# A change to a kernel

A Trainium2 kernel in raw Bass. Each change is traced through the code before it is run; then its result is given, and at the end why.

## The inputs

From the reference program:

~~~python
D_MODEL = 1024
BATCH = 1
SEQ = 512
DEPTH = 1
DEC_BATCH = 1
DEC_SEQ = 64
PAST_LEN = 512
CHUNK = 64
N_META = 16
EPS = 1e-6
ATT_HEADS = 8
ATT_KV_HEADS = 4
ATT_HEAD_DIM = 64
ATT_GROUP = ATT_HEADS // ATT_KV_HEADS
ATT_WIDTH = ATT_HEADS * ATT_HEAD_DIM
ATT_KV_WIDTH = ATT_KV_HEADS * ATT_HEAD_DIM
Q_BLOCK = 128
FORGET_BIAS_INIT = 3.0
HG_HEADS = 4
HG_KEY_DIM = 128
HG_VAL_DIM = 128
HG_KEY_WIDTH = HG_HEADS * HG_KEY_DIM
HG_VAL_WIDTH = HG_HEADS * HG_VAL_DIM
MIX_WIDTH = ATT_WIDTH + HG_VAL_WIDTH
IN_SPLITS = (ATT_WIDTH, ATT_KV_WIDTH, ATT_KV_WIDTH, ATT_HEADS,
             HG_KEY_WIDTH, HG_KEY_WIDTH, HG_VAL_WIDTH, HG_VAL_WIDTH)
IN_OFFSETS = tuple(int(o) for o in np.cumsum((0,) + IN_SPLITS))
IN_WIDTH = IN_OFFSETS[-1]
PEER_HEADS = 8
PEER_N_KEYS = 128
PEER_N_EXPERTS = PEER_N_KEYS * PEER_N_KEYS
PEER_TOPK = 16
PEER_HALF = 128
PEER_QUERY_DIM = 2 * PEER_HALF
PEER_TOKEN_BLOCK = 256
kernel_name = "fox_hgrn2_peer_streaming_step"
def setup_inputs(seed: int = 0) -> dict:
    key = jax.random.key(seed)
    ks = jax.random.split(key, 19)
    f32 = jnp.float32
    def nrm(k, shape, scale):
        return jax.random.normal(k, shape, f32) * scale
    return {
        "x_prompt": nrm(ks[0], (BATCH, SEQ, D_MODEL), 1.0),
        "x_sample": nrm(ks[1], (DEC_BATCH, DEC_SEQ, D_MODEL), 1.0),
        "cache_k": nrm(ks[2], (DEPTH, DEC_BATCH, PAST_LEN, ATT_KV_HEADS, ATT_HEAD_DIM), 1.0),
        "cache_v": nrm(ks[3], (DEPTH, DEC_BATCH, PAST_LEN, ATT_KV_HEADS, ATT_HEAD_DIM), 1.0),
        "cache_logf": jax.nn.log_sigmoid(FORGET_BIAS_INIT + nrm(ks[4], (DEPTH, DEC_BATCH, PAST_LEN, ATT_HEADS), 1.0)),
        "state_hgrn": nrm(ks[5], (DEPTH, DEC_BATCH, HG_HEADS, HG_KEY_DIM, HG_VAL_DIM), 0.5),
        "meta_tokens": nrm(ks[6], (N_META, D_MODEL), 1.0),
        "w_in": nrm(ks[7], (DEPTH, D_MODEL, IN_WIDTH), D_MODEL ** -0.5),
        "b_forget": FORGET_BIAS_INIT + nrm(ks[8], (DEPTH, ATT_HEADS), 0.1),
        "hg_lb_logits": nrm(ks[9], (DEPTH + 1, HG_KEY_WIDTH), 0.5),
        "hg_norm_gain": 1.0 + nrm(ks[10], (DEPTH, HG_VAL_WIDTH), 0.02),
        "w_out": nrm(ks[11], (DEPTH, MIX_WIDTH, D_MODEL), MIX_WIDTH ** -0.5),
        "norm1_gain": 1.0 + nrm(ks[12], (DEPTH, D_MODEL), 0.02),
        "norm2_gain": 1.0 + nrm(ks[13], (DEPTH, D_MODEL), 0.02),
        "peer_w_query": nrm(ks[14], (DEPTH, D_MODEL, PEER_HEADS * PEER_QUERY_DIM), D_MODEL ** -0.5),
        "peer_sub_keys": nrm(ks[15], (DEPTH, PEER_HEADS, 2, PEER_N_KEYS, PEER_HALF), PEER_HALF ** -0.5),
        "peer_expert_u": nrm(ks[16], (DEPTH, PEER_N_EXPERTS, D_MODEL), D_MODEL ** -0.5),
        "peer_expert_v": nrm(ks[17], (DEPTH, PEER_N_EXPERTS, D_MODEL), PEER_HEADS ** -0.5),
        "final_norm_gain": 1.0 + nrm(ks[18], (D_MODEL,), 0.02),
    }
def setup_inputs(seed=0):
    import zlib
    import numpy as np
    out = dict(_drawn_inputs(seed))
    spreads = {}
    factors = {'cache_logf': 10.075, 'hg_norm_gain': 3.152, 'final_norm_gain': 8.407, 'norm2_gain': 3.485}
    for name, (base, spread) in spreads.items():
        noise = np.random.default_rng([zlib.crc32(name.encode()), seed]).standard_normal(out[name].shape)
        drawn = base * np.exp(spread * noise) if base else spread * noise
        out[name] = __import__('jax').numpy.asarray(drawn.astype(out[name].dtype))
    for name, factor in factors.items():
        out[name] = (out[name] * factor).astype(out[name].dtype)
    return out
~~~

## The kernel

This version passes the check below. Parts that the changes do not touch are left out, as marked.

~~~python
from contextlib import ExitStack
import concourse.bass as bass
from concourse import mybir
F32 = mybir.dt.float32
I32 = mybir.dt.int32
U32 = mybir.dt.uint32
ALU = mybir.AluOpType
ACT = mybir.ActivationFunctionType
AX_X = mybir.AxisListType.X
P = 128
D = 1024
DC = D // P
EPS = 1e-6
N_META = 16
N_SAMPLE = 64
SEQ = 512
PAST = 512
TILES = 1 + SEQ // P
HEADS = 8
KV_HEADS = 4
KV_W = 256
HD = 64
HG = 4
HK = 128
HW = HG * HK
IN_W = 3080
FG0 = 1024
GROUP_COLS = [0, 512, 1032, 1544, 2056, 2568]
G_Q, G_KV, G_HQ, G_HF, G_HI, G_HGATE = range(6)
FIRST_ORDER = [G_HQ, G_HF, G_HI, G_HGATE, G_Q, G_KV]
LATER_ORDER = [G_HQ, G_HF, G_HGATE, G_KV, G_Q, G_HI]
# ... lines 32 to 36 left out
SLOTS = PH * TOPK
GROUP = 16
S_GROUPS = SLOTS // 2 // GROUP
T_GROUPS = SLOTS // GROUP
GROUPS = S_GROUPS + (TILES - 1) * T_GROUPS
RING = 17
RING_D = 8
STRIP, QUAD = 32, 4
TABLES = 3
PARTS = TILES - 2
WO_RING = 5
LEVELS = [64, 32, 16, 8, 4, 2, 1]
NL = len(LEVELS)
# ... lines 50 to 62 left out
META0 = 64
# ... lines 64 to 66 left out
C_ID, C_FOLD, C_TRI, C_TRIS, C_MASK, C_IOTA = 0, 128, 256, 384, 512, 640
C_LEV = C_IOTA + TOPK
def build(nc, x_prompt, x_sample, cache_kt, cache_v, cache_logf, state_hgrn, meta_tokens, w_in,
# ... lines 70 to 73 left out
    with ExitStack() as ctx:
        def sb(name, shape, dt=F32):
            return ctx.enter_context(nc.sbuf_tensor(name, shape, dt))
        def sem(name):
            return ctx.enter_context(nc.semaphore(name))
        PA, PB, PC, PD = [ctx.enter_context(nc.psum_tensor(n, [P, D], F32)) for n in ("PA", "PB", "PC", "PD")]
# ... lines 80 to 94 left out
        ident = consts[:, C_ID:C_ID + P]
# ... lines 96 to 101 left out
        h2 = sb("h2", [P, D])
        rows = sb("rows", [P, D])
        rows_t = sb("rows_t", [P, D])
        w1 = sb("w1", [P, 2048])
        w2 = sb("w2", [P, 2048])
# ... lines 107 to 120 left out
        lev = sb("lev", [P, TILES * D])
# ... lines 122 to 155 left out
        staged_act, staged_dve, stored, dve_step, act_step = (sem(n) for n in (
            "staged_act", "staged_dve", "stored", "dve_step", "act_step"))
# ... lines 158 to 161 left out
        sc_done, sc_max, p_done, pt_done, pt_evac, o_done, att_done = (sem(n) for n in (
# ... lines 163 to 165 left out
        gram_done, at_ready, ho_done, ho_evac, st_done, st_new, mix_ready = (sem(n) for n in (
            "gram_done", "at_ready", "ho_done", "ho_evac", "st_done", "st_new", "mix_ready"))
        mixt_done, mixt_evac, x1_ready, h2_ready, x1_saved, h2t_done, h2t_evac = (sem(n) for n in (
# ... lines 169 to 173 left out
        v_free, vdiag_done, y_part_ready, y_part_saved = (sem(n) for n in (
            "v_free", "vdiag_done", "y_part_ready", "y_part_saved"))
        b_in, u_free, gelu_done, wgt_done = (sem(n) for n in (
            "b_in", "u_free", "gelu_done", "wgt_done"))
        mask_hgain_in, masks_ready, h2_copied, h2_doubled, wo_used = (sem(n) for n in (
# ... lines 179 to 192 left out
        def problems(t):
# ... lines 194 to 196 left out
            return [(0, N_SAMPLE, k_sample, SAMPLE_KEYS, past + [(PAST, N_SAMPLE)]),
                    (META0, N_META, k_prompt, N_META, [(0, N_META)])]
        def value_rows(t, q0, block, n, g):
            cols = slice(HD * g, HD * (g + 1))
            if t or q0 == META0:
                return v_pr[0:n, block, cols]
            if block < PAST // P:
                return rows_t[:, KV_W * block + HD * g:KV_W * block + HD * (g + 1)]
            return act[0:n, SV + HD * g:SV + HD * (g + 1)]
        def sums_in_of(t):
            return 4 + (1 + t if t else 0)
        def heads_before(t):
            return HEADS * sum(len(problems(i)) for i in range(t))
# ... lines 210 to 216 stand in the diff
        for place, n in ITEM_PLACES:
            item_plan[place] = list(range(n_items, n_items + n))
            sigmoid_plan[place] = last_items
# ... lines 220 to 227 left out
        def w_group(n):
            first = GROUP_COLS[(FIRST_ORDER + LATER_ORDER)[n]]
# ... lines 230 to 232 left out
        def columns_of(t):
            first = (S_GROUPS + T_GROUPS * (t - 1)) * GROUP
            return range(first, first + SLOTS) if t else range(SLOTS // 2)
# ... lines 236 to 240 left out
        def blocks_of(t):
            for c in range(strips_of(t)):
                for q in range(P // STRIP):
                    row, col = (c * STRIP, q * STRIP) if t else (q // 2 * N_SAMPLE + c * STRIP, q % 2 * STRIP)
# ... lines 245 to 273 left out
        for t in range(1, TILES + 1):
            for place in [place for place, _ in DOT_PLACES + NEXT_PLACES] + ["end", "last", "rest"]:
                of_keys, of_values = dots_at.get((t, place), ()), values_at.get((t, place), ())
                quads = len(of_values) // QUAD
                for i in range(max(1, quads)):
                    for k in of_keys[len(of_keys) * i // max(1, quads):len(of_keys) * (i + 1) // max(1, quads)]:
                        u_place[k] = len(order)
                        order.append((t, k, None))
# ... lines 282 to 287 stand in the diff
            return ap.rearrange("p (a two m) -> p a two m", two=2, m=m)
        block = ctx.enter_context(nc.Block())
        @block.sync
        def _(sp):
            sp.dma_start(gain_1, norm1_gain[0].partition_broadcast(P)).then_inc(gain_in, 16)
            sp.wait_ge(x_clear, 1)
            sp.dma_start(xt[0:N_SAMPLE, :], x_sample[0]).then_inc(x_in, 16)
            sp.dma_start(xt[META0:META1, :], meta_tokens).then_inc(x_in, 16)
# ... lines 296 to 308 left out
            for par in range(2):
                sp.dma_start(k_sample[0:HD, par:HEADS:2, 0:PAST], cache_kt).then_inc(past_in, 16)
# ... lines 311 to 318 left out
            sp.dma_start(w1[:, 0:(NL + 1) * P], constants[:, C_LEV:C_LEV + (NL + 1) * P]).then_inc(mask_hgain_in, 16)
# ... lines 320 to 324 left out
            sp.dma_start(v_pr[0:N_META, 0, :], act[META0:META1, SV:SV + KV_W]).then_inc(past_in, 16)
            sp.wait_ge(staged_dve, 4)
            for of_sample, of_prompt, at, n in ((new_k_sample, new_k_prompt, SK, KV_W),
                                                (new_v_sample, new_v_prompt, SV, KV_W),
                                                (new_logf_sample, new_logf_prompt, SLF, HEADS)):
                sp.dma_start(of_sample, act[0:N_SAMPLE, at:at + n]).then_inc(first_stored, 16)
                sp.dma_start(of_prompt[0:N_META], act[META0:META1, at:at + n]).then_inc(first_stored, 16)
# ... lines 332 to 337 left out
            for row, n0, first, n in ((k_sample[96:97], 0, 0, SAMPLE_KEYS), (q_sums, 0, PAST, N_SAMPLE),
                                      (k_prompt[96:97], 0, SAMPLE_KEYS, N_META), (q_sums, META0, SAMPLE_KEYS, N_META)):
                sp.dma_start(row[:, :, n0:n0 + n], sums_dram[:, first:first + n].unsqueeze(0)).then_inc(sums_in, 16)
# ... lines 341 to 343 left out
            sp.dma_start(k_prompt[96:97, :, N_META:PROMPT_KEYS], sums_dram[:, meta:meta + SEQ].unsqueeze(0)).then_inc(sums_in, 16)
            for t in range(TILES):
                if t:
                    sp.wait_ge(sc_done, heads_before(t))
                    first = meta + P * (t - 1)
                    sp.dma_start(q_sums, sums_dram[:, first:first + P].unsqueeze(0)).then_inc(sums_in, 16)
# ... lines 350 to 354 left out
                sp.wait_ge(at_ready, HG * (t + 1))
                if t:
                    sp.dma_start(xm, x_prompt[0, (t - 1) * P:t * P, :]).then_inc(x2_in, 16)
                else:
                    sp.dma_start(xm[0:N_SAMPLE, :], x_sample[0]).then_inc(x2_in, 16)
                    sp.dma_start(xm[META0:META1, :], meta_tokens).then_inc(x2_in, 16)
                def load_w_out(c):
                    slot, src = c % WO_RING, w_out[0] if c < DC else peer_w_query[0, :, D:2 * D]
                    sp.dma_start(w_out_sb[:, slot, :], src[c % DC * P:(c % DC + 1) * P, :]).then_inc(wo_in[slot], 16)
                sp.wait_ge(ho_done, HG * (t + 1))
# ... lines 365 to 375 left out
                if t == 0:
                    sp.wait_ge(st_new, 1)
                    sp.dma_start(new_state_sample.rearrange("h k v -> k h v"),
                                 state[:, 1, :].rearrange("p (h v) -> p h v", h=HG)).then_inc(state_saved, 16)
                if t > 1:
                    sp.wait_ge(y_part_ready, t - 1)
# ... lines 382 to 393 stand in the diff
            sp.wait_ge(h2_copied, TILES)
            sp.dma_start(rows[:, :], final_norm_gain.partition_broadcast(P)).then_inc(gain_in, 16)
# ... lines 396 to 399 left out
            sp.wait_ge(y_part_saved, 16 * PARTS)
            sp.wait_ge(sc_done, heads_before(TILES))
            sp.dma_start(y_part, y_dram.rearrange("t p n -> p t n")).then_inc(y_part_in, 16)
            for t in range(TILES):
# ... lines 404 to 406 left out
                else:
                    sp.dma_start(y_sample[0], x1_all[0:N_SAMPLE, 0:D]).then_inc(y_saved, 16)
# ... lines 409 to 411 left out
        def _(pool):
# ... lines 413 to 422 left out
            for buf, first, end, value in ((qa, 64, P, 0.0), (lev, 64, P, 0.0), (k_pr, 64, P, 0.0), (qa, 96, 97, -1.0),
                                           (lev, 64, 65, 1.0), (k_pr, 64, 65, 1.0), (state[:, 0, :], 0, P, 0.0)):
                pool.memset(buf[first:end, :], value).then_inc(cleared, 1)
# ... lines 426 to 428 left out
            def link(ins):
                steps[0] += 1
                ins.then_inc(pool_step, 1)
                pool.wait_ge(pool_step, steps[0])
            def store(at, src, n=512):
                pool.dma_start(staged.rearrange("t p n -> p t n")[:, :, at:at + n], src).then_inc(stored, 16)
            def to_prompt(out, src):
                pool.dma_start(out[N_META:N_META + SEQ].rearrange("(t p) n -> p t n", p=P), src).then_inc(stored, 16)
# ... lines 437 to 449 left out
            for g, group in enumerate(LATER_ORDER):
# ... lines 451 to 457 left out
                if group == G_HQ:
                    pool.tensor_tensor(buf_a, buf_a, buf_b, ALU.mult).then_inc(later_done, 1)
                    pool.wait_ge(later_done, 1)
                    pool.dma_start(staged.rearrange("t p n -> p t n")[:, :, SHQ:SHQ + 512], buf_a).then_inc(hq_stored, 16)
                elif group == G_HF:
# ... lines 463 to 465 left out
                    pool.tensor_scalar(buf_d, buf_c, -1.0, 1.0, ALU.mult, ALU.add).then_inc(later_hf, 1)
                    pool.wait_ge(later_hf, 1)
                    store(SHK, buf_d)
                elif group == G_HGATE:
                    pool.tensor_tensor(buf_e, buf_e, buf_f, ALU.mult).then_inc(later_done, 1)
# ... lines 471 to 491 left out
            def slot_free(i):
# ... lines 493 to 495 left out
                if k is not None:
                    pool.wait_ge(u_free, k + 1)
# ... lines 498 to 510 left out
        def _(eng):
            steps = [0]
            def link(ins):
                steps[0] += 1
                ins.then_inc(act_step, 1)
                eng.wait_ge(act_step, steps[0])
# ... lines 517 to 524 left out
            eng.activation(h2[:, :], PA[:, :], ACT.Copy).then_inc(ht_evac, 1)
# ... lines 526 to 531 left out
            def later_evac_of(t):
                eng.wait_ge(later_turned, t + 1)
                eng.activation(xt_all[:, t, :], PA[:, :], ACT.Copy).then_inc(later_evac, 1)
            eng.wait_ge(proj_done, 1)
            eng.activation(w2[:, 0:512], PC[:, 0:512], ACT.Exp, scale=-1.0).then_inc(e_done, 1)
            eng.wait_ge(proj_done, 2)
            eng.activation(w2[:, 512:1024], PC[:, 512:1024], ACT.Exp, scale=-1.0).then_inc(e_done, 1)
            eng.wait_ge(proj_done, 3)
            eng.activation(act[:, SHI:SHI + 512], PD[:, 0:512], ACT.Copy).then_inc(staged_act, 1)
            later_evac_of(0)
            eng.wait_ge(proj_done, 4)
            eng.activation(w2[:, 1024:1536], PD[:, 512:1024], ACT.Exp, scale=-1.0).then_inc(e_done, 1)
            eng.wait_ge(f_ready, 1)
            eng.activation(act[:, SHL:SHL + 512], w2[:, 512:1024], ACT.Ln).then_inc(staged_act, 1)
            later_evac_of(1)
            eng.wait_ge(proj_done, 5)
            eng.activation(act[:, SQ:SQ + 512], PB[:, 0:512], ACT.Copy).then_inc(staged_act, 1)
            later_evac_of(2)
            eng.wait_ge(proj_done, 6)
            eng.activation(act[:, SK:SK + 512], PB[:, 512:1024], ACT.Copy).then_inc(staged_act, 1)
            later_evac_of(3)
            def item_evacs(t, place):
                if t:
                    return
                for n in item_plan[place]:
                    eng.wait_ge(item_done, n + 1)
                    psum = PD[:, 512 * (n % 2):512 * (n % 2) + 512]
                    if n == 0:
                        eng.activation(later_u, psum[:, 0:LATER * HEADS].rearrange("p (t n) -> p t n", n=HEADS),
                                       ACT.Copy).then_inc(item_evac, 1)
# ... lines 562 to 584 left out
            def strip_weights(t):
                eng.wait_ge(wgt_done, t + 1)
                first = columns_of(t)[0]
# ... lines 588 to 605 left out
            def gelu(t):
                cols = columns_of(t)
                eng.wait_ge(u_free, cols[-1] + 1)
                eng.activation(dots_all[:, cols[0]:cols[-1] + 1], dots_all[:, cols[0]:cols[-1] + 1],
                               ACT.Gelu).then_inc(gelu_done, 1)
            for t in range(TILES):
# ... lines 612 to 614 left out
                eng.activation(qa[0:HD, :], PA[0:HD, :], ACT.Copy, scale=SCALE).then_inc(q_ready, 1)
# ... lines 616 to 619 left out
                def exponentials(a, q, h):
                    _, m, _, n, _ = q
                    eng.wait_ge(sc_max, a + 1)
                    if a >= 2:
# ... lines 624 to 650 stand in the diff
                        item_evacs(t, ("head", "meta")[n_q] + str(h))
                    turned(a + HEADS - 1, q)
                    a += HEADS
                eng.wait_ge(hg_in, t + 1)
                eng.activation(w1[:, 0:D], PA[:, :], ACT.Copy).then_inc(hg_in_evac, 1)
                eng.activation(w1[:, D:D + HW], PB[:, 0:HW], ACT.Copy).then_inc(hg_in_evac, 1)
# ... lines 657 to 659 left out
                exps = lev[:, first_level(t) * HW:(NL + 2) * HW]
                eng.activation(exps, exps, ACT.Exp).then_inc(lev_exp, 1)
                eng.wait_ge(ke_done, t + 1)
                eng.activation(w2[:, 0:HW], PB[:, HW:2 * HW], ACT.Copy).then_inc(ke_evac, 1)
                for place in ("masks", "gram1", "gram2"):
                    diagonals(t, place)
                    item_evacs(t, place)
                if t:
# ... lines 668 to 676 stand in the diff
                eng.wait_ge(mixt_done, t + 1)
                eng.activation(rows_t[:, :], PA[:, :], ACT.Copy).then_inc(mixt_evac, 1)
                inverse_root(1)
                diagonals(t, "rows")
                eng.wait_ge(h2t_done, t + 1)
                eng.activation(rows_t[:, :], PA[:, :], ACT.Copy).then_inc(h2t_evac, 1)
                eng.wait_ge(pq_done, t + 1)
                nq = P if t else N_SAMPLE
                eng.activation(w1[0:nq, 0:D], PB[0:nq, :], ACT.Copy).then_inc(pq_evac, 1)
                diagonals(t, "pq0")
                eng.wait_ge(wo_used, 2 * DC * (t + 1))
                eng.activation(w1[0:nq, D:2 * D], PC[0:nq, :], ACT.Copy).then_inc(pq_evac, 1)
                diagonals(t, "pq1")
                for n, psum in enumerate((PB, PC)):
                    eng.wait_ge(qt_done, 2 * t + n + 1)
                    eng.activation(queries_t[n].rearrange("p (m q) -> p m q", q=P)[:, :, 0:nq],
                                   psum[:, :].rearrange("p (m q) -> p m q", q=P)[:, :, 0:nq],
                                   ACT.Copy).then_inc(qt_evac, 1)
                diagonals(t, "top")
# ... lines 696 to 705 stand in the diff
            inverse_root(PARTS)
            diagonals(TILES, "rest")
            inverse_root(2)
        @block.tensor
        def _(pe):
# ... lines 711 to 750 left out
            def project_items(t, place):
                if t:
                    return
                for n in item_plan[place]:
                    if n >= 2:
                        pe.wait_ge(item_evac, n - 1)
                    psum = PD[:, 512 * (n % 2):512 * (n % 2) + 512]
# ... lines 758 to 766 left out
            def weighted_quads(psum, t, place):
                for n in values_at.get((t, place), ())[::QUAD]:
                    tile, first = value_of(n)
# ... lines 770 to 774 left out
                    for i in range(QUAD):
                        at = v_place[n + i]
                        pe.wait_ge(row_in[at % RING], 16 * (at // RING + 1))
                    pe.wait_ge(vdiag_done, n + QUAD)
                    for half in range(2):
                        for i in range(QUAD):
                            c, at = (first + i) % strips, (n + i) % RING_D
# ... lines 782 to 787 left out
            for t in range(TILES):
# ... lines 789 to 821 left out
                def scores(a, q, h):
                    q0, m, keys, n, _ = q
                    if n > 512 or h == 0:
                        pe.wait_ge(p_done, a)
                    else:
# ... lines 827 to 832 stand in the diff
                def turn_probs(a, q):
                    q0, m, _, _, blocks = q
                    pe.wait_ge(p_done, a + 1)
                    if a:
# ... lines 837 to 850 stand in the diff
                a = heads_before(t)
                for n_q, q in enumerate(problems(t)):
                    if n_q:
                        pe.wait_ge(att_done, 1)
                        pe.wait_ge(later_logf, 1)
                        for i in range(LATER):
                            last = pe.matmul(PC[0:HEADS, D - SEQ + i * P:D - SEQ + (i + 1) * P], later_f[:, i, :],
# ... lines 858 to 865 stand in the diff
                        project_items(t, ("head", "meta")[n_q] + str(h))
                        if h:
                            values(a + h - 1, q, h - 1)
                    turn_probs(a + HEADS - 1, q)
# ... lines 870 to 873 left out
                for h in range(HG):
                    cols = slice(h * HK, (h + 1) * HK)
                    pe.matmul(PA[:, cols], act[:, SHL + h * HK:SHL + (h + 1) * HK], tri, start=True, stop=True)
                for h in range(HG):
                    pe.transpose(PA[:, HW + h * HK:HW + (h + 1) * HK], act[:, SHQ + h * HK:SHQ + (h + 1) * HK], ident)
                for h in range(HG):
                    last = pe.transpose(PB[:, h * HK:(h + 1) * HK], act[:, SHK + h * HK:SHK + (h + 1) * HK], ident)
# ... lines 881 to 885 left out
                for h in range(HG):
                    last = pe.transpose(PB[:, HW + h * HK:HW + (h + 1) * HK],
                                        lev[:, NL * HW + h * HK:NL * HW + (h + 1) * HK], ident)
                last.then_inc(ke_done, 1)
                weighted_quads(PD, t, "masks")
                project_items(t, "masks")
# ... lines 892 to 900 stand in the diff
                    pe.matmul(psum[:, NL * P:(NL + 1) * P], w1[:, D + h * HK:D + (h + 1) * HK],
                              w1[:, HW + h * HK:HW + (h + 1) * HK], start=True, stop=True).then_inc(gram_done, 1)
# ... lines 903 to 912 stand in the diff
                    pe.wait_ge(st_new, ends_before(t))
                for h in range(HG):
# ... lines 915 to 920 left out
                outputs(HG - 1)
# ... lines 922 to 936 left out
                def streamed(c, out, n):
                    slot = c % WO_RING
                    per_tile = len(range(slot, 2 * DC, WO_RING))
                    pe.wait_ge(wo_in[slot], 16 * (per_tile * t + c // WO_RING + 1))
# ... lines 941 to 949 left out
                pe.wait_ge(h2_ready, t + 1)
                for c in range(DC):
                    last = pe.transpose(PA[:, c * P:(c + 1) * P], rows[:, c * P:(c + 1) * P], ident)
# ... lines 953 to 956 left out
                nq = P if t else N_SAMPLE
                pe.wait_ge(x1_ready, t + 1)
                for half in range(2):
                    for c in range(DC):
                        last = pe.matmul(PB[0:nq, half * 512:half * 512 + 512], rows_t[:, c * P:c * P + nq],
                                         w_query_sb[:, c, half * 512:half * 512 + 512], start=(c == 0), stop=(c == DC - 1))
# ... lines 963 to 968 stand in the diff
                for n, psum in enumerate((PB, PC)):
                    pe.wait_ge(pq_evac, 2 * t + n + 1)
                    for m in range(PH):
                        i = n * PH + m
                        last = pe.transpose(psum[:, m * P:m * P + nq], w1[0:nq, i * P:(i + 1) * P], ident[0:nq, 0:nq])
                    last.then_inc(qt_done, 1)
                pe.wait_ge(keys_in, 16 * (t + 1))
                for n, psum in enumerate((PA, PB)):
# ... lines 977 to 989 left out
        def _(eng):
            steps = [0]
            def link(ins):
                steps[0] += 1
                ins.then_inc(dve_step, 1)
                eng.wait_ge(dve_step, steps[0])
            roots = [0]
            def inverse_root(n, width):
                roots[0] += 1
                x, y, z = ss[:, 0:n], rstd[:, 0:n], newton[:, 0:n]
                eng.tensor_scalar(x, x, 1.0 / width, EPS, ALU.mult, ALU.add).then_inc(square_ready, 1)
# ... lines 1001 to 1013 left out
            eng.scalar_tensor_tensor(out=rows[:, :], in0=xt[:, :], scalar=rstd[:, 0:1], in1=gain_1,
                                     op0=ALU.mult, op1=ALU.mult).then_inc(h_ready, 1)
# ... lines 1016 to 1035 left out
            eng.tensor_tensor(fg_u, PA[:, 0:HEADS], b_fg, ALU.add).then_inc(fg_used, 1)
            eng.wait_ge(fg_used, 1)
            eng.scalar_tensor_tensor(out=fg_a, in0=fg_u, scalar=-1.0, in1=fg_u, op0=ALU.mult, op1=ALU.max).then_inc(fg_abs, 1)
# ... lines 1039 to 1046 left out
            eng.tensor_tensor(act[:, SHQ:SHQ + 512], PC[:, 0:512], w2[:, 0:512], ALU.mult).then_inc(staged_dve, 1)
# ... lines 1048 to 1053 left out
            eng.tensor_scalar(act[:, SHK:SHK + 512], f, -1.0, 1.0, ALU.mult, ALU.add).then_inc(staged_dve, 1)
            eng.wait_ge(e_done, 3)
            sigmoid(w2[:, 1024:1536])
            eng.tensor_tensor(act[:, SHG:SHG + 512], PD[:, 512:1024], w2[:, 1024:1536],
                              ALU.mult).then_inc(staged_dve, 1)
            eng.wait_ge(mask_hgain_in, 32)
            eng.tensor_copy(level_masks[:, :], w1[:, 0:(NL + 1) * P]).then_inc(masks_ready, 1)
            eng.wait_ge(masks_ready, 1)
            def item_sigmoids(t, place):
                if t:
                    return
                for n in sigmoid_plan[place]:
                    if n == 0 or not with_sigmoid(group_of(n)[0]):
                        continue
                    g, i = group_of(n)
                    e = {G_HQ: buf_b, G_HF: buf_c, G_HGATE: buf_f}[LATER_ORDER[g]][:, i, :]
                    eng.wait_ge(item_evac, n + 1)
# ... lines 1071 to 1084 stand in the diff
            def weights(t):
                cols = columns_of(t)
                eng.wait_ge(gelu_done, t + 1)
                w = dots_all[:, cols[0]:cols[-1] + 1]
                eng.tensor_tensor(w, w, gate_all[:, cols[0]:cols[-1] + 1], ALU.mult).then_inc(wgt_done, 1)
            for t in range(TILES):
                eng.wait_ge(qk_turned, t + 1)
                turned = PB[0:HD, 0:KV_HEADS * P].rearrange("p (g q) -> p g q", q=P)
                eng.wait_ge(cleared, 7)
                for par in range(2):
                    if t:
                        first = N_META + P * (t - 1)
                        eng.tensor_copy(k_prompt[0:HD, par:HEADS:2, first:first + P], turned).then_inc(k_ready, 1)
                    else:
                        link(eng.tensor_copy(k_sample[0:HD, par:HEADS:2, PAST:SAMPLE_KEYS], turned[:, :, 0:N_SAMPLE]))
                        eng.tensor_copy(k_prompt[0:HD, par:HEADS:2, 0:N_META],
                                        turned[:, :, META0:META1]).then_inc(k_ready, 1)
                if t == 0:
# ... lines 1103 to 1107 left out
                    eng.tensor_copy(sums_first[:, SAMPLE_KEYS:SAMPLE_KEYS + N_META],
                                    PC[0:HEADS, PAST + P:PAST + P + N_META]).then_inc(sums_ready, 1)
# ... lines 1110 to 1114 left out
                for n_q, (q0, m, _, n, _) in enumerate(problems(t)):
# ... lines 1116 to 1126 left out
                    for h in range(HEADS):
                        eng.wait_ge(sc_done, a + 1)
                        psum = score_psum(a, n)
                        for k0 in ([n - m] if n // 512 == (n - m) // 512 or n <= 512 else [n - m, 512]):
                            k1 = 512 if (n > 512 and k0 < 512) else n
                            j = k0 - (n - m)
                            link(eng.tensor_tensor(psum[0:m, k0:k1], psum[0:m, k0:k1],
                                                   consts[0:m, C_MASK + j:C_MASK + j + k1 - k0], ALU.add))
                        link(eng.tensor_reduce(negmax[0:m, h:h + 1], psum[0:m, 0:n], AX_X, ALU.max))
                        eng.tensor_scalar(negmax[0:m, h:h + 1], negmax[0:m, h:h + 1], -1.0, None,
                                          ALU.mult).then_inc(sc_max, 1)
# ... lines 1138 to 1140 left out
                        item_sigmoids(t, ("head", "meta")[n_q] + str(h))
                    eng.wait_ge(p_done, a)
                    link(eng.reciprocal(psums[0:m, :], psums[0:m, :]))
# ... lines 1144 to 1153 stand in the diff
                sums = w1[:, 0:HW]
                sums_h = sums.rearrange("p (h q) -> p h q", h=HG)
                if t == 0:
                    link(eng.memset(lev[:, NL * HW:(NL + 1) * HW], 0.0))
                for l in range(first_level(t), NL):
                    m = LEVELS[l]
                    out, src = halves(lev[:, l * HW:(l + 1) * HW], HW // (2 * m), m), halves(sums, HW // (2 * m), m)
                    mid = src[:, :, 0, m - 1:m].to_broadcast([P, HW // (2 * m), m])
                    eng.tensor_tensor(out[:, :, 0, :], mid, src[:, :, 0, :], ALU.subtract)
                    eng.tensor_tensor(out[:, :, 1, :], src[:, :, 1, :], mid, ALU.subtract)
                to_end = lev[:, NL * HW:(NL + 1) * HW].rearrange("p (h q) -> p h q", h=HG)
# ... lines 1165 to 1168 left out
                eng.tensor_copy(lev[:, (NL + 1) * HW:(NL + 2) * HW], sums).then_inc(lev_ready, 1)
# ... lines 1170 to 1179 left out
                eng.tensor_tensor(lev[:, NL * HW:(NL + 1) * HW], lev[:, NL * HW:(NL + 1) * HW], keys, ALU.mult)
                from_start = lev[:, (NL + 1) * HW:(NL + 2) * HW]
                if ends_before(t):
                    eng.wait_ge(st_new, ends_before(t))
                for i, (_, r0, n, _) in enumerate(ends(t)):
                    link(eng.tensor_copy(e_end[:, HG * i:HG * (i + 1)],
                                         from_start.rearrange("p (h q) -> p h q", h=HG)[:, :, r0 + n - 1]))
                eng.tensor_tensor(from_start, from_start, queries, ALU.mult).then_inc(lev_mul, 1)
                some_dots(t, "masks")
                item_sigmoids(t, "masks")
                for h in range(HG):
# ... lines 1191 to 1197 stand in the diff
                                      AX_X, ALU.add).then_inc(at_ready, 1)
                    eng.wait_ge(at_ready, HG * t + h + 1)
                    if h in (1, 2):
                        some_dots(t, f"gram{h}")
                for i, (which, _, _, psum) in enumerate(ends(t)):
                    eng.wait_ge(ho_done, HG * (t + 1))
                    eng.wait_ge(st_done, ends_before(t) + i + 1)
                    for h in range(HG):
                        s = state[:, which, h * HK:(h + 1) * HK]
                        last = eng.scalar_tensor_tensor(out=s, in0=s, scalar=e_end[:, HG * i + h:HG * i + h + 1],
                                                        in1=psum[:, h * HK:(h + 1) * HK], op0=ALU.mult, op1=ALU.add)
# ... lines 1209 to 1213 left out
                eng.wait_ge(ho_evac, t + 1)
# ... lines 1215 to 1224 left out
                eng.tensor_tensor(rows[:, HW:2 * HW], o, act[:, SHG:SHG + HW], ALU.mult).then_inc(mix_ready, 1)
# ... lines 1226 to 1231 left out
                eng.tensor_tensor(xm[0:n, :], xm[0:n, :], PB[0:n, :], ALU.add).then_inc(x1_ready, 1)
# ... lines 1233 to 1236 left out
                eng.scalar_tensor_tensor(out=rows[:, :], in0=xm, scalar=rstd[:, 0:1], in1=gain_2,
                                         op0=ALU.mult, op1=ALU.mult).then_inc(h2_ready, 1)
# ... lines 1239 to 1288 left out
                first = columns_of(t)[0]
                if t >= TABLES:
                    eng.wait_ge(v_free, values_before(t - TABLES + 1))
                for row, col, to_row, to_col in blocks_of(t):
                    at = t % TABLES * SLOTS + to_col
                    eng.tensor_copy(idx_v[to_row:to_row + STRIP, at:at + STRIP], e_part[0][row:row + STRIP, col:col + STRIP])
                eng.tensor_copy(idx_all[:, first:first + n], e_part[0][:, 0:n]).then_inc(chosen, 1)
# ... lines 1296 to 1298 left out
                eng.tensor_tensor(gate_all[:, first:first + n].rearrange("p (h k) -> p h k", k=TOPK), gates,
                                  gsum[:, 0:ph].unsqueeze(2).to_broadcast([P, ph, TOPK]), ALU.mult).then_inc(top_done, 1)
# ... lines 1301 to 1303 left out
            def finish(t0, t1):
# ... lines 1305 to 1310 left out
                for t in range(t0, t1):
                    x1 = x1_all[:, t * D:(t + 1) * D]
                    eng.scalar_tensor_tensor(out=x1, in0=x1, scalar=rstd[:, t - t0:t - t0 + 1], in1=rows[:, :],
                                             op0=ALU.mult, op1=ALU.mult).then_inc(y_ready, 1)
# ... lines 1315 to 1369 left out
~~~

## The check

Each version is built for the chip and then run in the instruction-level simulator with its race detector on. The run must end, and the outputs must be finite and agree with the reference within bounds. A version can fail by a data race, a semaphore race, a deadlock, NaN or inf, wrong values, a read of memory that it has not written, or a refusal by the build. The simulator fills memory that was never written with NaN and refuses most reads of bytes that still belong to an earlier tile.

## Change 1, to the kernel above

~~~diff
--- before.py
+++ after.py
@@ -210,7 +210,7 @@
         def first_level(t):
             return 0 if t else 1
         def ends(t):
-            return [(0, 0, P, PC)] if t else [(1, 0, N_SAMPLE, PC), (0, META0, N_META, PB)]
+            return [(0, 0, P, PB[:, HW:2 * HW])] if t else [(1, 0, N_SAMPLE, PC), (0, META0, N_META, PB)]
         def ends_before(t):
             return sum(len(ends(i)) for i in range(t))
         item_plan, sigmoid_plan, n_items, last_items = {}, {}, 0, []
@@ -282,6 +282,17 @@
                     for n in of_values[i * QUAD:(i + 1) * QUAD]:
                         v_place[n] = len(order)
                         order.append((t, None, n))
+        h2_dots = PC
+        def turned_psum(t, i):
+            if t < TILES - 1:
+                return PB[:, i * P:(i + 1) * P]
+            return PB[:, (i - 1) * P:i * P] if i else PA[:, 5 * P:6 * P]
+        def attended(t):
+            return PB[:, HW:2 * HW] if t else PC[:, 0:HW]
+        def gram_psum(t, h):
+            return PA if t else (PA, PB)[h % 2]
+        def recurrent(t):
+            return PB[:, 0:HW] if t else PC[:, HW:2 * HW]
         def score_psum(a, n):
             return PA[:, 0:n] if n > 512 else PA[:, 512 * (a % 2):512 * (a % 2) + n]
         def halves(ap, n, m):
@@ -382,12 +393,13 @@
                     sp.dma_start(y_dram[t - 2], h2[:, :]).then_inc(y_part_saved, 16)
                 sp.wait_ge(x1_ready, t + 1)
                 sp.dma_start(x1_dram[t], xm).then_inc(x1_saved, 16)
+                if t == 0:
+                    sp.wait_ge(h2_ready, 1)
+                    for first in (0, N_SAMPLE):
+                        sp.dma_start(h2[first:first + N_SAMPLE, :], rows[0:N_SAMPLE, :]).then_inc(h2_doubled, 16)
                 for c in range(DC + WO_RING, 2 * DC):
                     sp.wait_ge(wo_used, 2 * DC * t + c - WO_RING + 1)
                     load_w_out(c)
-                if t == 0:
-                    sp.wait_ge(h2_copied, 1)
-                    sp.dma_start(h2[N_SAMPLE:P, :], rows[0:N_SAMPLE, :]).then_inc(h2_doubled, 16)
             sp.wait_ge(st_new, ends_before(TILES))
             sp.dma_start(new_state_prompt.rearrange("h k v -> k h v"),
                          state[:, 0, :].rearrange("p (h v) -> p h v", h=HG)).then_inc(state_saved, 16)
@@ -624,27 +636,30 @@
                         eng.wait_ge(pt_done, a - 1)
                     eng.activation(w1[0:m, D * (a % 2):D * (a % 2) + n], score_psum(a, n)[0:m, :], ACT.Exp,
                                    bias=negmax[0:m, h:h + 1], accum_out=psums[0:m, h:h + 1]).then_inc(p_done, 1)
-                def turned(a, q):
+                def turned(a, q, t=t):
                     _, m, _, _, blocks = q
                     eng.wait_ge(pt_done, a + 1)
                     if a >= 2:
                         eng.wait_ge(o_done, a - 1)
-                    src = PB[:, 0:5 * P].rearrange("p (b q) -> p b q", q=P)
                     dst = w2[:, D * (a % 2):D * (a % 2) + 5 * P].rearrange("p (b q) -> p b q", q=P)
                     whole = [i for i, (_, k) in enumerate(blocks) if k == P]
                     short = [(i, k) for i, (_, k) in enumerate(blocks) if k < P][0]
                     if whole:
-                        eng.activation(dst[:, whole[0]:whole[-1] + 1, 0:m], src[:, whole[0]:whole[-1] + 1, 0:m],
+                        first = 0 if t == TILES - 1 else whole[0]
+                        src = PB[:, first * P:(first + len(whole)) * P].rearrange("p (b q) -> p b q", q=P)
+                        eng.activation(dst[:, whole[0]:whole[-1] + 1, 0:m], src[:, :, 0:m],
                                        ACT.Copy).then_inc(pt_evac, 1)
                     i, k = short
-                    eng.activation(dst[0:k, i, 0:m], src[0:k, i, 0:m], ACT.Copy).then_inc(pt_evac, 1 if whole else 2)
+                    eng.activation(dst[0:k, i, 0:m], turned_psum(t, i)[0:k, 0:m], ACT.Copy).then_inc(pt_evac, 1 if whole else 2)
                 a = heads_before(t)
                 for n_q, q in enumerate(problems(t)):
                     if n_q:
                         eng.wait_ge(att_done, 1)
                     for h in range(HEADS):
+                        if h and t == TILES - 1:
+                            turned(a + h - 1, q)
                         exponentials(a + h, q, h)
-                        if h:
+                        if h and t < TILES - 1:
                             turned(a + h - 1, q)
                         if n_q == 0:
                             diagonals(t, f"head{h}")
@@ -668,9 +683,11 @@
                     gelu(t - 1)
                 if t > 1:
                     eng.wait_ge(v_free, values_before(t - 1))
+                    if t > 2:
+                        eng.wait_ge(y_part_saved, 16 * (t - 2))
                     eng.activation(h2[:, :], PD[:, :], ACT.Copy).then_inc(y_part_ready, 1)
                 eng.wait_ge(ho_done, HG * (t + 1))
-                eng.activation(w1[:, 0:HW], PC[:, HW:2 * HW], ACT.Copy).then_inc(ho_evac, 1)
+                eng.activation(w1[:, 0:HW], recurrent(t), ACT.Copy).then_inc(ho_evac, 1)
                 diagonals(t, "norm")
                 item_evacs(t, "norm")
                 inverse_root(HG)
@@ -696,10 +713,9 @@
                 eng.wait_ge(less_max, t + 1)
                 gates = gate_new[:, 0:TOPK * top_heads(t)]
                 eng.activation(gates, gates, ACT.Exp).then_inc(gate_exp, 1)
-                if t > 1:
-                    eng.wait_ge(y_part_saved, 16 * (t - 1))
-                n = P if t else N_SAMPLE
-                eng.activation(h2[0:n, :], rows[0:n, :], ACT.Copy).then_inc(h2_copied, 1)
+                if t == 0:
+                    eng.wait_ge(h2_doubled, 32)
+                eng.activation(h2_dots[:, :], (rows if t else h2)[:, :], ACT.Copy).then_inc(h2_copied, 1)
             diagonals(TILES, "end")
             gelu(TILES - 1)
             diagonals(TILES, "last")
@@ -827,6 +843,8 @@
                         pe.wait_ge(p_done, a - 1)
                     for k0 in range(0, n, 512):
                         k1 = min(n, k0 + 512)
+                        if k0 and t:
+                            pe.wait_ge(pt_evac, 2 * a)
                         last = pe.matmul(score_psum(a, n)[0:m, k0:k1], qa[:, h * P + q0:h * P + q0 + m],
                                          keys[:, h, k0:k1], start=True, stop=True)
                     last.then_inc(sc_done, 1)
@@ -837,14 +855,14 @@
                         pe.wait_ge(pt_evac, 2 * a)
                     for i, (k0, k) in enumerate(blocks):
                         p0 = D * (a % 2) + k0
-                        last = pe.transpose(PB[0:k, i * P:i * P + m], w1[0:m, p0:p0 + k], ident[0:m, 0:m])
+                        last = pe.transpose(turned_psum(t, i)[0:k, 0:m], w1[0:m, p0:p0 + k], ident[0:m, 0:m])
                     last.then_inc(pt_done, 1)
                 def values(a, q, h):
                     q0, m, _, _, blocks = q
                     pe.wait_ge(pt_evac, 2 * (a + 1))
                     for i, (k0, k) in enumerate(blocks):
                         at = D * (a % 2) + i * P
-                        last = pe.matmul(PC[0:m, h * HD:(h + 1) * HD], w2[0:k, at:at + m],
+                        last = pe.matmul(attended(t)[0:m, h * HD:(h + 1) * HD], w2[0:k, at:at + m],
                                          value_rows(t, q0, i, k, h // (HEADS // KV_HEADS)),
                                          start=(i == 0), stop=(i == len(blocks) - 1))
                     last.then_inc(o_done, 1)
@@ -858,8 +876,10 @@
                                              consts[:, C_TRI:C_TRI + P], start=True, stop=True)
                         last.then_inc(sums_done, 1)
                     for h in range(HEADS):
+                        if h and t == TILES - 1:
+                            turn_probs(a + h - 1, q)
                         scores(a + h, q, h)
-                        if h:
+                        if h and t < TILES - 1:
                             turn_probs(a + h - 1, q)
                         if n_q == 0:
                             weighted_quads(PD, t, f"head{h}")
@@ -892,9 +912,11 @@
                 def grams(h):
                     if h == 1:
                         pe.wait_ge(ke_evac, t + 1)
-                    if h >= 2:
+                    if t and h:
+                        pe.wait_ge(at_ready, HG * t + h)
+                    elif h >= 2:
                         pe.wait_ge(at_ready, HG * t + h - 1)
-                    psum = (PA, PB)[h % 2]
+                    psum = gram_psum(t, h)
                     for l in range(first_level(t), NL):
                         both = lev[:, l * HW + h * HK:l * HW + (h + 1) * HK]
                         pe.matmul(psum[:, l * P:(l + 1) * P], both, both, start=True, stop=True)
@@ -903,10 +925,10 @@
                 def outputs(h):
                     pe.wait_ge(at_ready, HG * t + h + 1)
                     m = P if t else N_SAMPLE
-                    col = HW + h * HK
-                    pe.matmul(PC[:, col:col + HK], w1[:, D + HW + h * P:D + HW + (h + 1) * P],
+                    out = recurrent(t)[:, h * HK:(h + 1) * HK]
+                    pe.matmul(out, w1[:, D + HW + h * P:D + HW + (h + 1) * P],
                               act[:, SHI + h * HK:SHI + (h + 1) * HK], start=True, stop=False, skip_group_check=True)
-                    pe.matmul(PC[0:m, col:col + HK], lev[:, (NL + 1) * HW + h * HK:(NL + 1) * HW + h * HK + m],
+                    pe.matmul(out[0:m, :], lev[:, (NL + 1) * HW + h * HK:(NL + 1) * HW + h * HK + m],
                               state[:, 0 if t else 1, h * HK:(h + 1) * HK], start=False, stop=True,
                               skip_group_check=True).then_inc(ho_done, 1)
                 if t:
@@ -963,6 +985,8 @@
                 last.then_inc(pq_done, 1)
                 weighted_quads(PD, t, "pq0")
                 pe.wait_ge(ho_evac, t + 1)
+                if t:
+                    pe.wait_ge(u_free, columns_of(t - 1)[-1] + 1)
                 for c in range(DC, 2 * DC):
                     last = streamed(c, PC[0:nq, :], nq)
                 weighted_quads(PD, t, "pq1")
@@ -1071,14 +1095,12 @@
                     link(eng.tensor_scalar(e, e, 1.0, None, ALU.add))
                     eng.reciprocal(e, e).then_inc(item_sigmoid, 1)
             def dot(slot, out, free):
-                eng.scalar_tensor_tensor(out=slot, in0=slot, scalar=1.0, in1=h2[:, :], op0=ALU.mult,
+                eng.scalar_tensor_tensor(out=slot, in0=slot, scalar=1.0, in1=h2_dots[:, :], op0=ALU.mult,
                                          op1=ALU.mult, accum_out=out).then_inc(free, 1)
             def some_dots(t, place):
                 for k in dots_at.get((t, place), ()):
                     if k == columns_of(t - 1)[0]:
                         eng.wait_ge(h2_copied, t)
-                        if t == 1:
-                            eng.wait_ge(h2_doubled, 16)
                     at = u_place[k]
                     eng.wait_ge(row_in[at % RING], 16 * (at // RING + 1))
                     dot(ring[at % RING], dots_all[:, k:k + 1], u_free)
@@ -1144,10 +1166,10 @@
                     eng.wait_ge(o_done, a)
                     if t and n_q == 0:
                         eng.wait_ge(h2_copied, t)
-                        eng.wait_ge(h2_doubled, 16)
+                        eng.wait_ge(h2_doubled, 32)
                         eng.wait_ge(h2t_done, t)
                     eng.tensor_tensor(rows[q0:q0 + m, 0:HW].rearrange("p (h d) -> p h d", d=HD),
-                                      PC[0:m, 0:HW].rearrange("p (h d) -> p h d", d=HD),
+                                      attended(t)[0:m, :].rearrange("p (h d) -> p h d", d=HD),
                                       psums[0:m, :].unsqueeze(2).to_broadcast([m, HEADS, HD]),
                                       ALU.mult).then_inc(att_done, 1)
                 eng.wait_ge(hg_in_evac, 2 * (t + 1))
@@ -1191,7 +1213,7 @@
                     eng.wait_ge(gram_done, HG * t + h + 1)
                     masked = w2[:, D:2 * D]
                     c0 = first_level(t) * P
-                    link(eng.tensor_tensor(masked[:, c0:D], (PA, PB)[h % 2][:, c0:D],
+                    link(eng.tensor_tensor(masked[:, c0:D], gram_psum(t, h)[:, c0:D],
                                            level_masks[:, c0:D], ALU.mult))
                     eng.tensor_reduce(w1[:, D + HW + h * P:D + HW + (h + 1) * P],
                                       masked[:, c0:D].rearrange("p (l q) -> p q l", q=P),
~~~

### Trace

1. Hunks in order.
- `ends`: the state PSUM for t>0 moves from PC to `PB[:, HW:2*HW]` (PB bank 1).
- New helpers: `h2_dots = PC`; `turned_psum` (PB; last tile block 0 goes to PA columns 640..767, PA bank 1); `attended` (PB bank 1 for t>0); `gram_psum` (PA for t>0); `recurrent` (PB bank 0 for t>0).
- SP: two DMAs `rows[0:64]` into both halves of `h2`, after `h2_ready`; `h2_doubled` now ends at 32.
- ACT `turned`: new sources; last tile runs `turned` before `exponentials`.
- ACT: `y_part_saved` wait moves in front of the PD to `h2` copy; the `ho_evac` copy reads `recurrent(t)`.
- ACT tile end: the copy writes PC from `h2` (t=0) or `rows`.
- PE `scores`: added wait `pt_evac >= 2*a` for `k0 and t`; transposes go to `turned_psum`, values to `attended`; last tile reordered.
- PE `grams`, `outputs`: new waits and targets. PE waits on `u_free` before streaming into PC.
- DVE: `dot` reads PC; `h2_doubled` waits changed; attention and gram reads follow the helpers.

2. Shapes. A [128,1024] fp32 tensor is two banks, columns 0..511 and 512..1023. TILES=5. For t≥1 the blocks are one short block of 16 keys plus t whole ones; n=16+128t gives 144, 272, 400, 528. The line building them is left out. For t=1..3 the transposes fill PB columns 0..(t+1)·128-1, at most 511, so bank 0. For t=4 whole blocks 1..4 go to columns 0..511 and block 0 to PA 640. ACT `first=0`, `len(whole)=4` reads columns 0..511 into `dst` blocks 1..4, which matches. `attended` stays alone in PB bank 1.

3. Last tile, does PA bank 1 collide? Scores with n=528 write columns 512..527, and the block 0 transpose writes 640..767 of the same bank. `turn_probs(a-1)` waits `p_done >= a`, so the exponential of head a-1 has finished reading PA, and DVE finished before it through `sc_max`. The k0=512 matmul of head a waits `pt_evac >= 2*a`, so ACT has finished reading PA 640. The k0=0 matmul writes bank 0 while ACT reads bank 1, which are different banks. ACT runs `turned(a-1)` before `exponentials(a)`, and `turned` needs `pt_done >= a`, issued by PE before `scores(a)`. It also needs `o_done >= a-2`, from `values(a-3)`, issued two trips earlier. No cycle forms.

4. Values into PB bank 1. Head h+1's `start=True` clears the bank's bits only after head h's group is complete in PE order. In tiles t≥1 nothing else starts a group in that bank during attention. DVE reads `attended` after `o_done >= a`. Earlier readers of PB bank 1 (q/k turning, top scores of tile t-1) precede `k_ready` and `sc_max` on their engines.

5. After attention PE transposes `SHK` into PB bank 0 and writes PA. Does this race the new readers? DVE reads PB bank 1 at that time, another bank. ACT's last `turned` read of PB bank 0 and PA 640 is covered by `values` waiting `pt_evac >= 2*(a+1)`. The ke transposes into PB bank 1 need `lev` products that DVE issues after its attention read; the wait sits in lines 881 to 885, left out, and must be on a later DVE result.

6. Grams for t≥1. All four heads use PA. `grams(h)` waits `at_ready >= 4t+h`, the reduce of head h-1, which follows the linked `tensor_tensor` that read PA. For t=1: h=1 waits 5, h=3 waits 7. DVE increments after `gram_done >= 4t+h+1`. The order is serial with no cycle. For t=0 the `elif` keeps the old wait.

7. `outputs(h)` writes PB bank 0 for t≥1. The last reader is ACT's `w1[:, D:D+HW]` copy, counted on `hg_in_evac`; DVE waits `hg_in_evac >= 2*(t+1)` before any `at_ready` increment of the tile, and `outputs` waits `at_ready`. ACT's `ke_evac` read at that time is bank 1. Each head's two matmuls are adjacent, so `start=True` harms no open group.

8. State matmul into PB bank 1 for t≥1. The last reader is ACT's `ke_evac` copy; `grams(1)` waits `ke_evac >= t+1`, and the state matmul, in lines 922 to 936 left out, follows `outputs(HG - 1)`. DVE reads PB bank 1 after `st_done`, while ACT reads bank 0 after `ho_done`: two banks. Slicing `psum[:, h*HK:(h+1)*HK]` on the 512-wide view stays in range.

9. The out projection then writes PB (`xm + PB[0:n]`). It needs `mixt_evac`, which ACT issues after the `ho_evac` copy and after `mixt_done`, which follows `mix_ready`. DVE raises `mix_ready` after `wait_ge(ho_evac, t + 1)` and after its state update. Both new PB readers are finished through this chain.

10. PC as `h2_dots`. Writer: ACT at the end of tile t. Earlier PC users in tile t: the streamed projection, the `pq_evac` copy, the transposes, and ACT's `qt_evac` copy, all ahead of ACT's `less_max` wait. The printed top scores go to `(PA, PB)`. The dots of tile t-1 finished before PE's new `u_free` wait, which precedes `wo_used`, which ACT waits on. Readers: `some_dots` waits `h2_copied >= t` at the first column. During tile t+1 attended, recurrent and state have all left PC; the sums matmuls into PC run only in tile 0. `dot` has one PSUM tensor input, which is legal, and the ACT write is fp32.

11. Can the `u_free` wait block? `gelu(t - 1)` on ACT waits on the same count before the `ho_evac` copy, and PE waits `ho_evac >= t+1` on the line just above. The count is already met. For t=1 it is `SLOTS//2`.

12. Doubling DMAs at t=0. `h2` was written at line 525 by ACT and read by the first projections, all of which precede `h2_ready` through `proj_done` and the staging chain. The item projections read `xt_all` by name; their lines are left out. Both DMAs raise `h2_doubled` by 16, and both remaining waits ask for 32, the full count. ACT reads all 128 partitions, both halves written. `rows` is protected by DVE's `wait_ge(h2_doubled, 32)` before tile 1 overwrites it. SP's position: `h2_ready` depends on `x1_ready` and `inverse_root(1)`, not on the later `load_w_out` calls, so no cycle.

13. `h2` as staging. At t=2 ACT overwrites `h2`; its last reader was ACT's own tile 0 copy, ordered through `h2_copied` to DVE and many later semaphores. At t=3 the wait is 16, the save of `y_dram[0]`; at t=4 it is 32. Each save is issued only after `y_part_ready`, which follows the previous save's completion, so one DMA is in flight. The dropped wait for 48 is covered by SP's `wait_ge(y_part_saved, 16 * PARTS)` only for the reload; tail uses of `h2` or PC in lines 1301 to 1310 are left out.

14. Weighing. No printed line yields a race, cycle or unwritten read. The riskiest new access is the block 0 transpose into PA bank 1 beside the 528-wide scores, closed by `pe.wait_ge(pt_evac, 2 * a)` and `pe.wait_ge(p_done, a + 1)`. Remaining risk lies in left-out tail and PB waits. The forecast is a pass.

Verdict before the run: it passes the check (chance of passing: 62 in 100).

### Result

The version passed the check. It also gave the right result on a Trainium2 chip.

## Why change 1 passed

A near version failed with a data race:

~~~text
PsumBankConflict: PSUM bank conflict (core 0): DVE READ(PA) and the earlier PE WRITE(PA) both use PSUM bank 1, partitions 0-31, and nothing orders them: the earlier instruction is PE instruction #1867 and engine DVE is only synchronized with PE instructions through #1866.
Prior Instruction I-9510 :  PE Matmult wait:S[pt_evac]>=80 out=[dt.float32@PA_set+640:[[1024, 16], [1, 128]]] in=[dt.float32@consts_set:[[656, 128], [1, 128]], dt.float32@w1_set:[[2048, 128], [1, 16]]] start_tensor_calc=True stop_tensor_calc=True is_transpose=True tile_size=(128, 32) tile_position=(0, 0) 
[cut]
~~~

From that version to this one:

~~~diff
--- before.py
+++ after.py
@@ -657,6 +657,8 @@
                         eng.wait_ge(att_done, 1)
                     for h in range(HEADS):
+                        if h and t == TILES - 1:
+                            turned(a + h - 1, q)
                         exponentials(a + h, q, h)
-                        if h:
+                        if h and t < TILES - 1:
                             turned(a + h - 1, q)
                         if n_q == 0:
@@ -842,4 +844,6 @@
                     for k0 in range(0, n, 512):
                         k1 = min(n, k0 + 512)
+                        if k0 and t:
+                            pe.wait_ge(pt_evac, 2 * a)
                         last = pe.matmul(score_psum(a, n)[0:m, k0:k1], qa[:, h * P + q0:h * P + q0 + m],
                                          keys[:, h, k0:k1], start=True, stop=True)
@@ -873,6 +877,8 @@
                         last.then_inc(sums_done, 1)
                     for h in range(HEADS):
+                        if h and t == TILES - 1:
+                            turn_probs(a + h - 1, q)
                         scores(a + h, q, h)
-                        if h:
+                        if h and t < TILES - 1:
                             turn_probs(a + h - 1, q)
                         if n_q == 0:
~~~

The weak place is PA bank 1 (columns 512..1023) in the last tile. The 528-key scores spill into columns 512..527, and the change sends the 16-key transpose to `PA[:, 5 * P:6 * P]`; before the change it went to PB. The Trainium skill ("PSUM — Partial Sum Buffer") states the rule: two engines in one bank and 32-partition quadrant collide even at disjoint columns.

The message shows that transpose: `PA_set+640`, 16 partitions, `pt_evac>=80`, so `turn_probs` for a=40=`heads_before(4)`. In the near version PE issued it after `scores` of head 41. DVE waits only on `sc_done`, which covered PE through #1866, likely that head's last score matmul. The transpose, #1867, was therefore unordered against DVE's read of bank 1, likely the mask add or `tensor_reduce` of head 41.

The passing version runs `turn_probs(a + h - 1, q)` before `scores`, so `sc_done` comes after the transpose. `pe.wait_ge(pt_evac, 2 * a)`, 82 for head 41, holds the bank 1 score matmul until ACT has copied columns 640..767 out. `p_done >= a + 1` keeps the transpose behind the exponential of its own head. ACT runs `turned` before `exponentials`; by the code, the other order would wait in a cycle through `sc_max` and `pt_evac` (not run).

The trace in hindsight. The forecast was right. Step 3 decided it, and step 14 named the access that failed in the near version. Step 4 has one false detail: it lists the q/k turning among the readers of PB bank 1, but DVE's key copy reads `PB[0:HD, 0:KV_HEADS * P]`, columns 0..511 and so bank 0, and ACT's query copy reads PA. The slip did not affect the verdict. Step 3 checked DVE only for the previous head; it did not spell out the pair in the message, the transpose against DVE's read of the next scores, though the PE order and the `pt_evac` wait it quoted close that pair. Steps 2, 4, 5, 8, 9, 12 and 13 rested partly on left-out lines: the key blocks, PE's waits before reusing PB, the position of the state matmul, and tail uses of `h2` and PC. The detector reported no race there, and the chip run gave the right result.

To carry over. When a TensorE output moves into spare columns of a PSUM bank that another engine also uses, list every access to that bank and quadrant. Check that the semaphore each later reader waits on is raised after the new write in PE order, and that the next PE write to the bank waits for the new evacuation.
